# A change to a kernel

A Trainium2 kernel in raw Bass. Each change is traced through the code before it is run; then its result is given, and at the end why.

## The inputs

From the reference program:

~~~python
D_MODEL = 1024
BATCH = 1
SEQ = 256
DEPTH = 2
CHUNK = 64
N_HEADS = 16
N_KV_HEADS = 4
HEAD_DIM = 64
GROUP = N_HEADS // N_KV_HEADS
ATTN_WIDTH = N_HEADS * HEAD_DIM
KV_WIDTH = N_KV_HEADS * HEAD_DIM
WINDOW = 128
WINDOW_CHUNKS = WINDOW // CHUNK
ROPE_THETA = 10000.0
LRU_WIDTH = D_MODEL
LRU_BLOCKS = 16
LRU_BLOCK_DIM = LRU_WIDTH // LRU_BLOCKS
CONV_WIDTH = 4
LRU_C = 8.0
D_FF = ((8 * D_MODEL // 3 + 255) // 256) * 256
IN_WIDTH = 2 * LRU_WIDTH + ATTN_WIDTH + 2 * KV_WIDTH + 2 * D_MODEL
EPS = 1e-6
NEG_INF = -1e30
kernel_name = "hawk_swa_sink_parallel_hybrid"
_drawn_inputs = setup_inputs
def setup_inputs(seed: int = 0) -> dict:
    key = jax.random.key(seed)
    ks = jax.random.split(key, 24)
    f32 = jnp.float32
    def nrm(k, shape, fan_in):
        return jax.random.normal(k, shape, f32) * (fan_in ** -0.5)
    def gain(k):
        return 1.0 + 0.02 * jax.random.normal(k, (DEPTH, D_MODEL), f32)
    x = jax.random.normal(ks[0], (BATCH, SEQ, D_MODEL), f32)
    start = jax.random.randint(ks[1], (BATCH,), 0, 1024, dtype=jnp.int32) * CHUNK
    positions = start[:, None] + jnp.arange(SEQ, dtype=jnp.int32)[None, :]
    a0 = jax.random.uniform(ks[2], (DEPTH, LRU_WIDTH), f32, 0.9, 0.999)
    u0 = a0 ** (1.0 / LRU_C)
    lru_lambda = jnp.log(u0) - jnp.log1p(-u0)
    return {
        "x": x,
        "positions": positions,
        "pre_mix_g": gain(ks[3]),
        "w_in": nrm(ks[4], (DEPTH, D_MODEL, IN_WIDTH), D_MODEL),
        "conv_w": nrm(ks[5], (DEPTH, CONV_WIDTH, LRU_WIDTH), CONV_WIDTH),
        "conv_b": 0.01 * jax.random.normal(ks[6], (DEPTH, LRU_WIDTH), f32),
        "lru_wa": nrm(ks[7], (DEPTH, LRU_BLOCKS, LRU_BLOCK_DIM, LRU_BLOCK_DIM), LRU_BLOCK_DIM),
        "lru_ba": 0.01 * jax.random.normal(ks[8], (DEPTH, LRU_BLOCKS, LRU_BLOCK_DIM), f32),
        "lru_wx": nrm(ks[9], (DEPTH, LRU_BLOCKS, LRU_BLOCK_DIM, LRU_BLOCK_DIM), LRU_BLOCK_DIM),
        "lru_bx": 0.01 * jax.random.normal(ks[10], (DEPTH, LRU_BLOCKS, LRU_BLOCK_DIM), f32),
        "lru_lambda": lru_lambda,
        "attn_sinks": 0.5 * jax.random.normal(ks[11], (DEPTH, N_HEADS), f32),
        "w_pa": nrm(ks[12], (DEPTH, LRU_WIDTH, D_MODEL), LRU_WIDTH),
        "w_pb": nrm(ks[13], (DEPTH, ATTN_WIDTH, D_MODEL), ATTN_WIDTH),
        "w_o": nrm(ks[14], (DEPTH, D_MODEL, D_MODEL), D_MODEL),
        "post_mix_g": gain(ks[15]),
        "pre_ffn_g": gain(ks[16]),
        "w_ffn_gate": nrm(ks[17], (DEPTH, D_MODEL, D_FF), D_MODEL),
        "w_ffn_up": nrm(ks[18], (DEPTH, D_MODEL, D_FF), D_MODEL),
        "w_ffn_down": nrm(ks[19], (DEPTH, D_FF, D_MODEL), D_FF),
        "post_ffn_g": gain(ks[20]),
    }
def setup_inputs(seed=0):
    import zlib
    import numpy as np
    out = dict(_drawn_inputs(seed))
    spreads = {}
    factors = {'lru_ba': 23.346, 'lru_bx': 8.0, 'attn_sinks': 8.0, 'post_ffn_g': 3.559}
    for name, (base, spread) in spreads.items():
        noise = np.random.default_rng([zlib.crc32(name.encode()), seed]).standard_normal(out[name].shape)
        drawn = base * np.exp(spread * noise) if base else spread * noise
        out[name] = __import__('jax').numpy.asarray(drawn.astype(out[name].dtype))
    for name, factor in factors.items():
        out[name] = (out[name] * factor).astype(out[name].dtype)
    return out
~~~

## The kernel

This version passes the check below. Parts that the changes do not touch are left out, as marked.

~~~python
from contextlib import ExitStack
import numpy as np
import concourse.bass as bass
from concourse import mybir
P = 128
F32 = mybir.dt.float32
F32R = mybir.dt.float32r
I32 = mybir.dt.int32
ALU = mybir.AluOpType
ACT = mybir.ActivationFunctionType
AX = mybir.AxisListType
HEAD_DIM = 64
# ... lines 13 to 15 left out
EPS = 1e-6
GELU_CUBE = 0.044715
# ... lines 18 to 22 left out
    def __init__(self, sem, per_layer, start=0):
        self.sem, self.per_layer, self.start = sem, per_layer, start
    def at(self, layer, n):
        assert 1 <= n <= self.per_layer
        return self.sem, layer * self.per_layer + (self.start + n)
# ... lines 28 to 54 left out
def trunk(nc, x, positions, pre_mix_g, w_in, conv_w, conv_b, lru_wa, lru_ba, lru_wx, lru_bx,
          lru_lambda, attn_sinks, w_pa, w_pb, w_o, post_mix_g, pre_ffn_g, w_ffn_gate, w_ffn_up,
          w_ffn_down, post_ffn_g, out):
    _, S, D = x.shape
    DEPTH = w_in.shape[0]
    NT = S // P
    KD = D // P
    GROUPS = w_ffn_gate.shape[2] // 512
    TAIL_COL = 512 * GROUPS
# ... lines 64 to 68 left out
    PLAN = panel_plan(GROUPS)
    NPAN = len(PLAN)
    AT = {name: n for n, name in enumerate(PLAN)}
    COL_U, COL_G, COL_Q, COL_KV, COL_GA, COL_GB = 0, 1024, 2048, 3072, 3584, 4608
    with ExitStack() as ctx:
        def sb(name, shape, dt=F32):
            return ctx.enter_context(nc.sbuf_tensor(name, shape, dt))
        def sem(name):
            return ctx.enter_context(nc.semaphore(name))
# ... lines 78 to 82 left out
        XA = [sb(f"act_a_{s}", [P, KD, S], F32R) for s in ("hi", "lo")]
        XB = [sb(f"act_b_{s}", [P, KD, S], F32R) for s in ("hi", "lo")]
        xres = sb("x_residual", [P, NT, D])
        g_pre = sb("gain_pre", [P, D])
        g_post = sb("gain_post", [P, D])
        U = sb("lru_u", [P, KD, S + CW - 1])
        UC = sb("lru_uc", [P, KD, S])
        IG = sb("lru_i", [P, KD, S])
        AG = sb("lru_a", [P, KD, S])
        QTOK = sb("q_tok", [P, NT, D])
        KTOK = sb("k_tok", [P, NT, 4, P])
        VT = sb("v_tok", [P, NT, 256])
        VS = sb("v_shifted", [P, 256])
        QT = sb("q_feat", [P, KD, S])
# ... lines 97 to 109 left out
        digit = [sb(f"turns_{n}", [P, NT, 32]) for n in range(3)]
        turned_by = sb("turned_by", [P, NT, 32])
        cos = sb("cos", [P, NT, 32])
        sin = sb("sin_signed", [P, NT, 2, 32])
        sp_t = sb("softplus_t", [P, DEPTH, KD])
        sp_s = sb("softplus_s", [P, DEPTH, KD])
        sp_p = sb("softplus_p", [P, DEPTH, KD])
        mean_sq = sb("mean_square", [P, 8])
# ... lines 118 to 123 stand in the diff
        def bits(ap):
            return ap.bitcast(F32)
        def t_panel(ring, slot, kc):
            return ring[:, slot, :].rearrange("p (k f) -> p k f", k=kc)
        xn_hi, xn_lo = XA
        z_hi, z_lo = XB
        thA = QTOK
        bd_a, bd_x = (QT[:, k:k + 4, :].rearrange("p a (b d) -> p (a b) d", b=2) for k in (0, 4))
        junk = KTOK[:, :, :, :].rearrange("p t g d -> p (t g d)")
        h_lru = U[:, :, CW - 1:]
        merged = IG[:, :, :].rearrange("p (t k) s -> p t (k s)", t=NT)
        f_th_t = IG[:, 0:4, :].rearrange("p (t k) s -> p t (k s)", t=NT)
        f_silu_t = IG[:, 4:8, :].rearrange("p (t k) s -> p t (k s)", t=NT)
        f_prod_t = UC[:, :, :].rearrange("p (b k) s -> p b (k s)", b=4)
# ... lines 138 to 150 left out
        acc = ctx.enter_context(nc.psum_tensor("acc", [P, 4, 512], F32))
# ... lines 152 to 168 left out
        panel_used = signal("panel_used", NPAN)
        bd_loaded = signal("blockdiag_loaded", 64)
        pre_loaded = signal("gain_pre_loaded", 32)
        post_loaded = signal("gain_post_loaded", 32)
        ms_done = signal("mean_square_done", 8, 2)
        rstd_done = signal("rstd_done", 8, 2)
        xs_done = signal("normed_tile_done", 4)
# ... lines 176 to 213 left out
        m_hi_done = signal("mixed_hi_done", 4)
        m_lo_done = signal("mixed_lo_done", 4)
# ... lines 216 to 221 stand in the diff
        f_turned = signal("ffn_turned", 2 * GROUPS + 1)
        f_hi_done = signal("ffn_hi_done", 2 * GROUPS + 1)
        f_done = signal("ffn_done", 2 * GROUPS + 1)
        x_loaded = [sem(f"x_loaded_{t}") for t in range(NT)]
# ... lines 226 to 232 left out
        dve_step, act_step, pool_step, stored = (
            sem(n) for n in ("dve_step", "act_step", "pool_step", "stored"))
        USES = work_bank_uses(GROUPS)
        USE = {name: n for n, name in enumerate(USES)}
        FREED_BY = {"xn": (xa_done, 0), "u": (u_done, 0), "gates": (gates_done, 0),
# ... lines 238 to 245 left out
        def multiplied(name, c, t):
            first = {("kv", 0): 1, ("q0", 0): 2, ("pb", 1): 3, ("fg", 0): 5, ("fu", 0): 6}.get((name, c))
# ... lines 248 to 260 left out
        def _(sp):
# ... lines 262 to 297 left out
            def layer(l, last):
                for n in range(RAW, NPAN):
                    sp.wait_ge(*split_done.at(l, n - RAW + 1))
                    load(l, n)
                    if n == RAW:
                        sp.wait_ge(*cleared.at(l, 2))
# ... lines 304 to 308 left out
                    if n == 4 + RING + RAW:
                        sp.dma_start(g_pre[:, :], pre_ffn_g[l].partition_broadcast(P)).then_inc(pre_loaded.sem, 16)
                        sp.dma_start(g_post[:, :], post_mix_g[l].partition_broadcast(P)).then_inc(post_loaded.sem, 16)
                    if n == AT["fg", 2] + RING + RAW:
                        sp.dma_start(g_post[:, :], post_ffn_g[l].partition_broadcast(P)).then_inc(post_loaded.sem, 16)
                        if not last:
                            sp.dma_start(g_pre[:, :], pre_mix_g[l + 1].partition_broadcast(P)
                                         ).then_inc(pre_loaded.sem, 16)
                if not last:
                    for n in range(RAW):
# ... lines 319 to 332 stand in the diff
                                    base=0, pattern=[[-1, P]], channel_multiplier=1).then_inc(ident_done, 1)
            pool.wait_ge(pool_step, 3)
            steps = [3]
            def own(ins):
                steps[0] += 1
                ins.then_inc(pool_step, 1)
                pool.wait_ge(pool_step, steps[0])
            def rstd_of(n, ready, count):
                pool.wait_ge(*ready)
                nc.gpsimd.tensor_tensor(ms_eps[:, n:n + 1], mean_sq[:, n:n + 1], eps_t[:, :],
                                        ALU.add).then_inc(pool_step, 1)
# ... lines 344 to 349 stand in the diff
            nc.gpsimd.memset(bd_a, 0.0).then_inc(cleared.sem, 1)
            nc.gpsimd.memset(bd_x, 0.0).then_inc(cleared.sem, 1)
            steps[0] += 1
            rstd_of(0, (ms_done.sem, 1), steps[0])
            g = nc.gpsimd
            pool.wait_ge(pos_done, 1)
            for t in range(NT):
                own(g.tensor_scalar(ang[:, t, :], inv_freq[:, :], pos_f[:, t:t + 1], None, ALU.mult))
# ... lines 358 to 368 left out
            def less(n, piece):
                own(g.tensor_scalar(turned_by[:, :, :], digit[n][:, :, :], pieces[piece], None, ALU.mult))
                ins = g.tensor_tensor(ang[:, :, :], ang[:, :, :], turned_by[:, :, :], ALU.subtract)
# ... lines 372 to 375 left out
            for n in range(3):
# ... lines 377 to 380 left out
                if n == 0:
                    steps[0] += 1
                    rstd_of(1, (ms_done.sem, 2), steps[0])
            for n, piece in ((2, 1), (1, 2), (0, 3), (2, 2), (1, 3), (2, 3)):
                less(n, piece)
            base = steps[0]
            nc.gpsimd.memset(U[:, :, 0:CW - 1], 0.0).then_inc(history_done, 1)
            pool.wait_ge(history_done, 1)
            def layer(l, last):
                for c in range(KD):
                    if c % 2 == 0:
# ... lines 392 to 399 stand in the diff
                    nc.gpsimd.memset(bd_x, 0.0).then_inc(cleared.sem, 1)
            for_layers(pool, layer)
        @block.tensor
        def _(pe):
            mm = nc.tensor.matmul
            def turn_x(l, first, name, t):
                for h in range(2):
                    dst = claim(l, name, 2 * t + h)
                    if h == 0:
                        pe.wait_ge(*xs_done.at(l, first // 2 + t + 1))
                    for k in range(4):
                        f = (4 * h + k) * P
                        last = nc.tensor.transpose(dst[:, k * P:k * P + P], QTOK[:, t, f:f + P], ident[:, :])
                    last.then_inc(turned.sem, 1)
            def claim(l, name, n):
                k = USE[name, n]
                if k >= 4:
                    before, m = USES[k - 4]
                    freed, first = FREED_BY[before]
                    pe.wait_ge(*freed.at(l, first + m + 1))
# ... lines 420 to 424 left out
            def layer(l, last_layer):
# ... lines 426 to 445 left out
                def t_panel_product(name, j, dst, hi, lo, t):
                    n = AT[name, j]
                    wh, wl = t_panel(w_hi, SLOT[n], 4), t_panel(w_lo, SLOT[n], 4)
                    for k in range(4):
                        last = t_products(dst, hi, lo, 4 * (j % 2) + k, t, wh[:, k, :], wl[:, k, :],
                                          j % 2 == 0 and k == 0, j % 2 == 1 and k == 3)
                    return last
                def t_product(name, j, dsts, hi, lo):
                    split_ready(AT[name, j])
                    for t in range(NT):
                        last = t_panel_product(name, j, dsts[t], hi, lo, t)
                    last.then_inc(panel_used.sem, 1)
# ... lines 458 to 463 left out
                def tile_pass(t, parts, hi, lo, before_last=None):
                    for i, (name, j0, dst) in enumerate(parts):
                        for j in (j0, j0 + 1):
                            if before_last and i == len(parts) - 1 and j == j0 + 1:
                                before_last()
                            if t == 0:
                                split_ready(AT[name, j])
                            last = t_panel_product(name, j, dst, hi, lo, t)
                            if t == NT - 1:
# ... lines 473 to 482 stand in the diff
                    return last
                def scores(c):
                    k0, nk = key_span(c)
                    for par in range(2):
# ... lines 487 to 491 left out
                        for g in range(4):
                            last = mm(acc[:, par, g * P:g * P + nk],
                                      q_rows[rows, c, 2 * g * CHUNK:2 * (g + 1) * CHUNK],
                                      KT[rows, g, k0:k0 + nk], start=True, stop=True)
                        last.then_inc(scored.sem, 1)
                def turn_p(c):
                    for par in range(2):
# ... lines 499 to 503 left out
                        for g in range(4):
                            last = nc.tensor.transpose(acc[:, 2 + par, g * P:g * P + P],
# ... lines 506 to 523 left out
                def turn_qk(m0, m1):
                    for m in range(m0, m1):
# ... lines 526 to 528 left out
                        for k in range(4):
                            if m < 4:
                                t, h = m % 2, m // 2
                                src = QTOK[:, t, (4 * h + k) * P:(4 * h + k + 1) * P]
                            else:
                                src = KTOK[:, m - 4, k, :]
                            last = nc.tensor.transpose(dst[:, k * P:k * P + P], src, ident[:, :])
                        last.then_inc(qk_turned.sem, 1)
                def turn_m(c, t):
                    dst = claim(l, "turn_m", 2 * c + t)
                    pe.wait_ge(*m_done.at(l, 2 * c + t + 1))
                    for k in range(4):
                        last = nc.tensor.transpose(dst[:, k * P:k * P + P],
                                                   merged[:, t, 512 * c + k * P:512 * c + k * P + P], ident[:, :])
                    last.then_inc(m_turned.sem, 1)
                def turn_f(c):
                    for t in range(NT):
                        nk = 4 if c < GROUPS else 2
                        if nk == 4 or t == 0:
                            dst = claim(l, "turn_f", 2 * c + t)
                        pe.wait_ge(*f_up.at(l, 2 * c + t + 1))
                        for k in range(nk):
                            col = (k + (t * nk if nk == 2 else 0)) * P
                            last = nc.tensor.transpose(dst[:, col:col + P],
# ... lines 553 to 564 stand in the diff
                    tile_pass(t, [("kv", 0, acc[:, 2 * t, :]), ("q0", 0, acc[:, 2 * t + 1, :])], xn_hi, xn_lo,
                              (lambda: turn_x(l, 0, "xn", 1)) if t == 0 else None)
                f_product("u", 0, xn_hi, xn_lo)
# ... lines 568 to 608 left out
                for t in range(NT):
                    for j in range(4):
# ... lines 611 to 620 left out
                        last = row_panel(n, 2 * j, z_hi, z_lo, t, j == 0, j == 3)
                        if t == NT - 1:
                            last.then_inc(panel_used.sem, 1)
                        elif j == 3:
                            last.then_inc(tile0.sem, 1)
                for t in range(NT):
                    pe.wait_ge(*xa_done.at(l, 6 + 2 * t))
                    dsts = [claim(l, name, t)[:, :] for name in ("fg", "fu")]
                    tile_pass(t, [("fg", 0, dsts[0]), ("fu", 0, dsts[1])], xn_hi, xn_lo,
                              (lambda: turn_x(l, 4, "h", 1)) if t == 0 else None)
                for c in range(1, GROUPS):
# ... lines 632 to 638 stand in the diff
                        for t in range(NT):
                            last = down_panel(j, t, j == 0, False)
# ... lines 641 to 657 stand in the diff
            step = [0]
            def own(ins):
                step[0] += 1
                ins.then_inc(act_step, 1)
                act.wait_ge(act_step, step[0])
            activate = nc.scalar.activation
            act.dma_start(pos_i[:, :], positions.rearrange("a (t p) -> p (a t)", p=P),
                          allow_slow_non_contiguous=True).then_inc(pos_loaded, 16)
            act.dma_start(sink_rows[:, :, :], attn_sinks.rearrange("l h -> (l h)").partition_broadcast(P)
                          .rearrange("p (l h) -> p l h", l=DEPTH)).then_inc(sinks_loaded, 16)
            def signalled(ins, sem, value):
                ins.then_inc(sem, 1)
                act.wait_ge(sem, value)
            def split_hi(l, n):
# ... lines 672 to 678 stand in the diff
                    m = first + 2 * t + h + 1
                    act.wait_ge(*turned.at(l, m))
                    activate(xn_hi[:, 4 * h:4 * h + 4, P * t:P * t + P],
                             bank(name, 2 * t + h)[:, :].rearrange("p (k s) -> p k s", k=4), ACT.Copy
                             ).then_inc(xa_hi_done.sem, 1)
            act.wait_ge(x_loaded[0], 16)
            mean_square(0, xres[:, 0, :], ms_done.sem, 1)
# ... lines 686 to 688 left out
            mean_square(1, xres[:, 1, :], ms_done.sem, 2)
            act.wait_ge(exp_ready, 1)
            activate(sp_t[:, :, :], sp_s[:, :, :], ACT.Exp, scale=-1.0).then_inc(exp_done, 1)
# ... lines 692 to 697 left out
            activate(cos[:, :, :], digit[0][:, :, :], ACT.Sin).then_inc(sines_done, 1)
            act.sem_clear(act_step)
            def layer(l, last_layer):
                step[0] = 0
                def done(ins, sig, n):
                    ins.then_inc(sig.sem, 1)
# ... lines 704 to 707 left out
                def norm(m, n, src):
                    mean_square(n, src, *ms_done.at(l, m))
# ... lines 710 to 773 left out
                def exps(c):
# ... lines 775 to 778 left out
                    for par in range(2):
                        for g in range(4):
                            h = 4 * par + g
                            ins = activate(prob(c)[:, par, g, 0:nk], acc[:, par, g * P:g * P + nk], ACT.Exp,
                                           bias=sm[:, c, 1, h:h + 1], scale=HEAD_DIM ** -0.5,
                                           accum_out=sm[:, c, 2, h:h + 1])
# ... lines 785 to 797 left out
                def m_hi_part(c, t):
                    act.wait_ge(*m_turned.at(l, 2 * c + t + 1))
                    done(activate(z_hi[:, 4 * c:4 * c + 4, P * t:P * t + P], four(bank("turn_m", 2 * c + t)[:, :]),
                                  ACT.Copy, scale=0.5), m_hi_done, 2 * c + t + 1)
                def silu_tanh(c, t):
                    name, width = ("fg", 512) if c < GROUPS else ("fgu", 256)
                    sig, n = multiplied(name, c % GROUPS if c < GROUPS else 0, t)
# ... lines 805 to 825 stand in the diff
                    if name == "gelu":
                        gelu_square(j)
# ... lines 828 to 832 left out
                    if (name, j) == ("wo", 0):
                        act.wait_ge(*tile0.at(l, 4))
                        norm(1, 2, acc[:, 0:2, :].rearrange("p b f -> p (b f)"))
                    if (name, j) == ("wo", 1):
                        act.wait_ge(*x_done.at(l, 1))
# ... lines 838 to 840 left out
                    if (name, j) == ("wo", 3):
                        panels_hi(n - 1)
                        act.wait_ge(*panel_used.at(l, n + 1))
# ... lines 844 to 896 left out
                    if (name, j) == ("wo", 3):
                        act.wait_ge(*x_done.at(l, 2))
# ... lines 899 to 903 left out
                act.wait_ge(*tile0.at(l, 7))
                norm(5, 6, acc[:, 0:2, :].rearrange("p b f -> p (b f)"))
                def next_hi(n):
                    act.wait_ge(*panel_used.at(l, LAST_OF[n] + 1))
                    split_hi(l + 1, n)
                if not last_layer:
                    next_hi(0)
                    act.wait_ge(*x_done.at(l, 3))
# ... lines 912 to 920 stand in the diff
                    next_hi(3)
                    xa_hi(l + 1, 0, "xn", 1)
                    own(activate(idle[:, :], eps_t[:, :], ACT.Copy))
# ... lines 924 to 926 left out
        def _(dve):
            v = nc.vector
            step = [0]
            def count(ins):
                step[0] += 1
                ins.then_inc(dve_step, 1)
            def own(ins):
                count(ins)
                dve.wait_ge(dve_step, step[0])
            def signalled(ins, sem, value):
                ins.then_inc(sem, 1)
                dve.wait_ge(sem, value)
            def split_lo(l, n):
                dve.wait_ge(*hi_done.at(l, n + 1))
                v.tensor_tensor(w_lo[:, SLOT[n], :], raw[:, n % RAW, :], bits(w_hi[:, SLOT[n], :]),
                                ALU.subtract).then_inc(split_done.sem, 1)
            def normed(l, column, ready, t, gains):
                dve.wait_ge(*ready)
                dve.wait_ge(*pre_loaded.at(l, 16 * gains))
                v.scalar_tensor_tensor(QTOK[:, t, :], xres[:, t, :], rstd[:, column:column + 1], g_pre[:, :],
                                       ALU.mult, ALU.mult).then_inc(xs_done.sem, 1)
# ... lines 948 to 982 left out
            v.tensor_scalar(digit[0][:, :, :], digit[0][:, :, :], -1.0, float(np.pi / 2), ALU.mult,
                            ALU.add).then_inc(sines_ready, 1)
# ... lines 985 to 999 left out
            own(v.tensor_scalar(sinks[:, :, 1, :], sinks[:, :, 0, :], -1.0, None, ALU.mult))
            dve.wait_ge(sines_done, 1)
            dve.sem_clear(dve_step)
            def layer(l, last_layer):
                step[0] = 0
                def done(ins, sig, n):
                    ins.then_inc(sig.sem, 1)
# ... lines 1007 to 1014 stand in the diff
                    return ps.rearrange("p (k s) -> p k s", k=2)
                def conv(j):
                    dve.wait_ge(*tap_done.at(l, 2 * j + 2))
                    for k in range(1, CW):
                        for c in (2 * j, 2 * j + 1):
                            if k > 1:
                                dve.wait_ge(dve_step, step[0] - (k < CW - 1 or c % 2 == 0))
                            ins = v.scalar_tensor_tensor(UC[:, c, :], U[:, c, k:k + S], vec[:, k, c:c + 1],
# ... lines 1023 to 1027 left out
                def rope(name, t):
# ... lines 1029 to 1031 left out
                    width = heads * HEAD_DIM
                    ps = acc[:, b, 0:width]
# ... lines 1034 to 1037 left out
                    halves = ps.rearrange("p (h i d) -> p h i d", i=2, d=32)
# ... lines 1039 to 1043 left out
                    for i in range(2):
                        s2 = sin[:, t, i, :].unsqueeze(1).broadcast_to([P, heads, 32])
                        ins = v.tensor_tensor(t2[:, :, i, :], halves[:, :, 1 - i, :], s2, ALU.mult)
# ... lines 1047 to 1052 left out
                    if name == "kv":
                        for copy in range(2):
                            ins = v.tensor_tensor(KTOK[:, t, :, 64 * copy:64 * copy + 64],
                                                  t1.rearrange("p (h d) -> p h d", d=64),
                                                  GT[:, 1, 0:width].rearrange("p (h d) -> p h d", d=64), ALU.add)
                    else:
                        q = 512 * (name == "q1")
                        ins = v.tensor_tensor(QTOK[:, t, q:q + 512], t1, GT[:, 1, :], ALU.add)
# ... lines 1061 to 1101 left out
                def softmax(c):
                    _, nk = key_span(c)
                    dve.wait_ge(*sink_exp.at(l, c + 1))
                    own(v.tensor_tensor(sm[:, c, 4, :], sm[:, c, 2, :], sm[:, c, 3, :], ALU.add))
# ... lines 1106 to 1108 left out
                    done(v.tensor_tensor(p, p, inv.broadcast_to([P, 2, 4, nk]), ALU.mult), p_done, c + 1)
                def o_lo_part(c):
                    dve.wait_ge(*o_hi_done.at(l, c + 1))
# ... lines 1112 to 1125 stand in the diff
                    for t in range(NT):
                        dve.wait_ge(*gate_th.at(l, 2 * c + t + 1))
                        sig, n = multiplied("pa", c, t)
                        dve.wait_ge(*sig.at(l, n))
                        cols = slice(512 * c, 512 * c + 512)
                        done(v.scalar_tensor_tensor(merged[:, t, cols], thA[:, t, cols], 1.0,
                                                    bank("pa", 2 * c + t)[:, :], ALU.add, ALU.mult),
                             ya_read, 2 * c + t + 1)
                def branch_b(c, t):
# ... lines 1135 to 1137 left out
                    cols = slice(512 * c, 512 * c + 512)
# ... lines 1139 to 1143 left out
                def m_lo_part(c, t):
                    dve.wait_ge(*m_hi_done.at(l, 2 * c + t + 1))
                    ks, cols = slice(4 * c, 4 * c + 4), slice(P * t, P * t + P)
# ... lines 1147 to 1149 left out
                def silu(c, t):
                    if c:
                        dve.wait_ge(*f_up.at(l, 2 * c + t - 1))
                    dve.wait_ge(*f_th.at(l, 2 * c + t + 1))
                    ps = bank("fg", 2 * c + t)[:, :] if c < GROUPS else bank("fgu", t)[:, 0:256]
                    w = 512 if c < GROUPS else 256
                    done(v.scalar_tensor_tensor(f_silu_t[:, t, 0:w], f_th_t[:, t, 0:w], 1.0, ps, ALU.add, ALU.mult),
                         f_gate, 2 * c + t + 1)
                def f_product(c, t):
                    if c < GROUPS:
                        sig, n = multiplied("fu", c, t)
                        dve.wait_ge(*sig.at(l, n))
                        ps, w = bank("fu", 2 * c + t)[:, :], 512
# ... lines 1163 to 1170 stand in the diff
                        for t in range(NT):
# ... lines 1172 to 1185 stand in the diff
                    done(ins, f_done, 2 * c + 1)
                own(v.tensor_copy(vec[:, :, :], vecs[:, bass.ds(l, 1), :, :].rearrange("p o v k -> p (o v) k")))
                own(v.tensor_copy(sink[:, :, :], sinks[:, bass.ds(l, 1), :, :].rearrange("p o n h -> p (o n) h")))
                for n, (name, j) in enumerate(PLAN[:AT["down", 2 * GROUPS - 3]]):
# ... lines 1190 to 1206 left out
                    if (name, j) == ("pb", 2):
                        branch_b(1, 0)
# ... lines 1209 to 1221 stand in the diff
                            f_product(0, 0)
                    elif name == "fg" and j % 2:
# ... lines 1224 to 1227 left out
                    elif name == "fu" and j % 2:
# ... lines 1229 to 1266 left out
                        m_lo_part(0, 1)
                    if (name, j) == ("pb", 3):
# ... lines 1269 to 1289 stand in the diff
                    xa_lo(l + 1, 0, "xn", 1)
                    own(v.tensor_copy(sm[:, 0, 5, 0:1], eps_t[:, :]))
# ... lines 1292 to 1310 left out
~~~

## The check

Each version is built for the chip and then run in the instruction-level simulator with its race detector on. The run must end, and the outputs must be finite and agree with the reference within bounds. A version can fail by a data race, a semaphore race, a deadlock, NaN or inf, wrong values, a read of memory that it has not written, or a refusal by the build. The simulator fills memory that was never written with NaN and refuses most reads of bytes that still belong to an earlier tile. The race detector takes semaphore waits and drains, with what follows from them, as order. Queue order serves between TensorE's matmuls and transposes, except in the row-tile case below; on another engine it does not order a compute instruction's write after an earlier compute instruction's read, whatever the distance. It also counts as data races, when nothing orders them, two engines on one PSUM bank and 32-partition quadrant, reads included; two matmuls from different row tiles of one tiling mode into one bank and quadrant; and two Pool instructions in which different Q7 cores both read or both write the same 16 partitions, the cores being counted from each operand's start partition. A wait on an engine's compute instruction covers its earlier compute instructions. Most reads of SBUF or PSUM bytes last written under another tensor's name are refused, padding included.

## Change 1, to the kernel above

~~~diff
--- before.py
+++ after.py
@@ -118,6 +118,8 @@
         ms_eps = sb("mean_square_eps", [P, 8])
         rstd = sb("rstd", [P, 8])
         eps_t = sb("eps", [P, 1])
+        eps4_t = sb("eps_times_4", [P, 1])
+        half_r2 = sb("half_rstd_squared", [P, 2])
         idle = sb("unread", [P, 1])
         mhalf = sb("minus_half", [P, 1])
         sm = sb("softmax_small", [P, 4, 6, 8])
@@ -216,6 +218,7 @@
         tile0 = signal("first_tile_multiplied", 7)
         branch_read = signal("branch_psum_read", 4)
         x_done = signal("x_updated", 4)
+        half_multiplied, half_updated = (sem(n) for n in ("last_tile_half_multiplied", "last_tile_half_updated"))
         f_th = signal("silu_tanh", 2 * GROUPS + 2)
         f_gate = signal("silu_done", 2 * GROUPS + 2)
         f_up = signal("ffn_product_done", 2 * GROUPS + 2)
@@ -319,14 +322,18 @@
                         sp.wait_ge(*split_done.at(l, 1 + max(m for m in range(NPAN) if m % RAW == n)))
                         load(l + 1, n)
             for_layers(sp, layer)
-            for t in range(NT):
-                sp.wait_ge(*x_done.at(DEPTH - 1, 3 + t))
-                sp.dma_start(out[0, P * t:P * t + P, :], xres[:, t, :]).then_inc(stored, 16)
-            sp.wait_ge(stored, 32)
+            sp.wait_ge(*x_done.at(DEPTH - 1, 3))
+            sp.dma_start(out[0, 0:P, :], xres[:, 0, :]).then_inc(stored, 16)
+            sp.wait_ge(half_updated, 1)
+            sp.dma_start(out[0, P:S, 0:512], xres[:, 1, 0:512]).then_inc(stored, 16)
+            sp.wait_ge(*x_done.at(DEPTH - 1, 4))
+            sp.dma_start(out[0, P:S, 512:D], xres[:, 1, 512:D]).then_inc(stored, 16)
+            sp.wait_ge(stored, 48)
         @block.gpsimd
         def _(pool):
             nc.gpsimd.memset(ident[:, :], 0.0).then_inc(pool_step, 1)
             nc.gpsimd.memset(eps_t[:, :], EPS).then_inc(pool_step, 1)
+            nc.gpsimd.memset(eps4_t[:, :], 4 * EPS)
             nc.gpsimd.memset(mhalf[:, :], -0.5).then_inc(pool_step, 1)
             pool.wait_ge(pool_step, 1)
             nc.gpsimd.affine_select(out=ident[:, :], in_=ident[:, :], compare_op=ALU.not_equal, fill=1.0,
@@ -344,6 +351,17 @@
                 pool.wait_ge(pool_step, count)
                 nc.gpsimd.tensor_tensor(rstd[:, n:n + 1], ms_eps[:, n:n + 1], mhalf[:, :],
                                         ALU.pow).then_inc(rstd_done.sem, 1)
+            def half_rstd_of(n, ready, count, count2):
+                pool.wait_ge(*ready)
+                nc.gpsimd.tensor_tensor(ms_eps[:, n:n + 1], mean_sq[:, n:n + 1], eps4_t[:, :],
+                                        ALU.add).then_inc(pool_step, 1)
+                pool.wait_ge(pool_step, count)
+                nc.gpsimd.tensor_tensor(rstd[:, n:n + 1], ms_eps[:, n:n + 1], mhalf[:, :],
+                                        ALU.pow).then_inc(pool_step, 1)
+                pool.wait_ge(pool_step, count2)
+                t = (n - 3) // 2
+                nc.gpsimd.tensor_tensor(half_r2[:, t:t + 1], rstd[:, n:n + 1], rstd[:, n:n + 1],
+                                        ALU.mult).then_inc(rstd_done.sem, 1)
             for i, v in enumerate(ROPE_THETA ** (-np.arange(0, HEAD_DIM, 2) / HEAD_DIM)):
                 ins = nc.gpsimd.memset(inv_freq[:, i:i + 1], float(v))
             own(ins)
@@ -392,8 +410,21 @@
                         pool.wait_ge(*u_done.at(l, c // 2 + 1))
                     nc.gpsimd.tensor_scalar(UC[:, c, :], U[:, c, 0:S], vec[:, 0, c:c + 1], vec[:, 4, c:c + 1],
                                             ALU.mult, ALU.add).then_inc(tap_done.sem, 1)
+                step = base
                 for m, n in enumerate(NORM_ORDER[:4] + [6, 7] if last else NORM_ORDER):
-                    rstd_of(n, ms_done.at(l, m + 1), l * 8 + (base + 1 + m))
+                    step += 1
+                    if n in (3, 5):
+                        half_rstd_of(n, ms_done.at(l, m + 1), l * 10 + step, l * 10 + (step + 1))
+                        step += 1
+                    elif last and n == 7:
+                        pool.wait_ge(*ms_done.at(l, m + 1))
+                        nc.gpsimd.tensor_scalar(ms_eps[:, 7:8], mean_sq[:, 7:8], mean_sq[:, 0:1], EPS,
+                                                ALU.add, ALU.add).then_inc(pool_step, 1)
+                        pool.wait_ge(pool_step, l * 10 + step)
+                        nc.gpsimd.tensor_tensor(rstd[:, 7:8], ms_eps[:, 7:8], mhalf[:, :],
+                                                ALU.pow).then_inc(rstd_done.sem, 1)
+                    else:
+                        rstd_of(n, ms_done.at(l, m + 1), l * 10 + step)
                 if not last:
                     pool.wait_ge(*x_done.at(l, 4))
                     nc.gpsimd.memset(bd_a, 0.0).then_inc(cleared.sem, 1)
@@ -473,10 +504,10 @@
                                 last.then_inc(panel_used.sem, 1)
                         if t == 0:
                             last.then_inc(tile0.sem, 1)
-                def row_panel(n, k0, hi, lo, t, first, final):
+                def row_panel(n, k0, hi, lo, t, first, final, halves=range(2)):
                     wh, wl = t_panel(w_hi, SLOT[n], 2), t_panel(w_lo, SLOT[n], 2)
                     for kk in range(2):
-                        for half in range(2):
+                        for half in halves:
                             cols = slice(512 * half, 512 * half + 512)
                             last = t_products(acc[:, 2 * t + half, :], hi, lo, k0 + kk, t, wh[:, kk, cols],
                                               wl[:, kk, cols], first and kk == 0, final and kk == 1)
@@ -553,12 +584,13 @@
                                                        f_prod_t[:, 2 * (c % 2) + t, k * P:k * P + P], ident[:, :])
                         if nk == 4 or t == 1:
                             last.then_inc(f_turned.sem, 1)
-                def down_panel(j, t, first, final):
+                def down_panel(j, t, first, final, halves=range(2)):
                     c = j // 2
                     if t == 0:
                         split_ready(AT["down", j])
                         pe.wait_ge(*f_done.at(l, min(2 * c + 2, 2 * GROUPS + 1)))
-                    return row_panel(AT["down", j], 4 * (c % 2) + 2 * (j % 2), z_hi, z_lo, t, first, final)
+                    return row_panel(AT["down", j], 4 * (c % 2) + 2 * (j % 2), z_hi, z_lo, t, first, final,
+                                     halves)
                 for t in range(NT):
                     pe.wait_ge(vec_copied, 1)
                     pe.wait_ge(*xa_done.at(l, 2 * t + 2))
@@ -632,7 +664,7 @@
                     t_pair("fg", c, xn_hi, xn_lo)
                     t_pair("fu", c, xn_hi, xn_lo, between=lambda: turn_f(c - 1))
                     if c == 1:
-                        pe.wait_ge(*branch_read.at(l, 2))
+                        pe.wait_ge(*x_done.at(l, 2))
                     for j in (2 * c - 2, 2 * c - 1):
                         if j == 2 * GROUPS - 3:
                             continue
@@ -641,17 +673,24 @@
                         last.then_inc(panel_used.sem, 1)
                 t_pair("fgu", 0, xn_hi, xn_lo, between=lambda: turn_f(GROUPS - 1))
                 end = 2 * GROUPS
-                for t in range(NT):
+                for j in range(end - 3, end + 1):
+                    if j == end - 1:
+                        turn_f(GROUPS)
+                    last = down_panel(j, 0, False, j == end)
+                last.then_inc(tile0.sem, 1)
+                if last_layer:
+                    for half in range(2):
+                        for j in range(end - 3, end + 1):
+                            last = down_panel(j, 1, False, j == end, range(half, half + 1))
+                            if half == 1:
+                                last.then_inc(panel_used.sem, 1)
+                        if half == 0:
+                            last.then_inc(half_multiplied, 1)
+                else:
                     for j in range(end - 3, end + 1):
-                        if t == 0 and j == end - 1:
-                            turn_f(GROUPS)
-                        if t == 1 and j == end and not last_layer:
+                        if j == end:
                             turn_x(l + 1, 0, "xn", 0)
-                        last = down_panel(j, t, False, j == end)
-                        if t == NT - 1:
-                            last.then_inc(panel_used.sem, 1)
-                        elif j == end:
-                            last.then_inc(tile0.sem, 1)
+                        down_panel(j, 1, False, j == end).then_inc(panel_used.sem, 1)
             for_layers(pe, layer)
         @block.scalar
         def _(act):
@@ -672,7 +711,8 @@
                 act.wait_ge(*raw_loaded[n % RAW].at(l, LOADED[n]))
                 activate(w_hi[:, SLOT[n], :], raw[:, n % RAW, :], ACT.Copy).then_inc(hi_done.sem, 1)
             def mean_square(n, src, sem, value):
-                signalled(activate(junk[:, :], src, ACT.Square, scale=D ** -0.5,
+                scale = (2 if n in (3, 5) else 1) * D ** -0.5
+                signalled(activate(junk[:, :], src, ACT.Square, scale=scale,
                                    accum_out=mean_sq[:, n:n + 1]), sem, value)
             def xa_hi(l, first, name, t):
                 for h in range(2):
@@ -805,21 +845,24 @@
                     act.wait_ge(*sig.at(l, n))
                     if c:
                         act.wait_ge(*f_gate.at(l, 2 * c + t - 1))
+                    if c == 0:
+                        act.wait_ge(*rstd_done.at(l, 2 + 2 * t))
                     ps = bank(name, 2 * c + t if c < GROUPS else t)[:, 0:width]
-                    done(activate(f_th_t[:, t, 0:width], ps, ACT.Tanh, scale=0.5), f_th, 2 * c + t + 1)
+                    done(activate(f_th_t[:, t, 0:width], ps, ACT.Tanh, scale=rstd[:, 3 + 2 * t:4 + 2 * t]),
+                         f_th, 2 * c + t + 1)
                 def f_hi_part(c):
                     if c < GROUPS:
                         for t in range(NT):
                             act.wait_ge(*f_turned.at(l, 2 * c + t + 1))
                             k = 4 * (c % 2)
                             done(activate(z_hi[:, k:k + 4, P * t:P * t + P], four(bank("turn_f", 2 * c + t)[:, :]),
-                                          ACT.Copy, scale=0.5), f_hi_done, 2 * c + t + 1)
+                                          ACT.Copy, scale=2.0), f_hi_done, 2 * c + t + 1)
                     else:
                         act.wait_ge(*f_turned.at(l, 2 * c + 1))
                         k = 4 * (c % 2)
                         ps = bank("turn_f", 2 * c)[:, :].rearrange("p (t k s) -> p k t s", t=2, k=2)
                         done(activate(z_hi[:, k:k + 2, :].rearrange("p k (t s) -> p k t s", t=2), ps, ACT.Copy,
-                                      scale=0.5), f_hi_done, 2 * c + 1)
+                                      scale=2.0), f_hi_done, 2 * c + 1)
                 for n, (name, j) in enumerate(PLAN[:AT["down", 2 * GROUPS - 3]]):
                     if name == "u":
                         done(activate(two(U[:, :, CW - 1:], j), pair(used("u", j)), ACT.Copy), u_done, j + 1)
@@ -912,9 +955,15 @@
                     norm(6, 0, xres[:, 0, :])
                     next_hi(1)
                     xa_hi(l + 1, 0, "xn", 0)
-                act.wait_ge(*panel_used.at(l, NPAN))
-                norm(6 if last_layer else 7, 7, acc[:, 2:4, :].rearrange("p b f -> p (b f)"))
-                if not last_layer:
+                if last_layer:
+                    act.wait_ge(half_multiplied, 1)
+                    activate(junk[:, 0:512], acc[:, 2, :], ACT.Square, scale=D ** -0.5, accum_out=mean_sq[:, 0:1])
+                    act.wait_ge(*panel_used.at(l, NPAN))
+                    activate(junk[:, 512:1024], acc[:, 3, :], ACT.Square, scale=D ** -0.5,
+                             accum_out=mean_sq[:, 7:8]).then_inc(ms_done.sem, 1)
+                else:
+                    act.wait_ge(*panel_used.at(l, NPAN))
+                    norm(7, 7, acc[:, 2:4, :].rearrange("p b f -> p (b f)"))
                     next_hi(2)
                     act.wait_ge(*x_done.at(l, 4))
                     norm(8, 1, xres[:, 1, :])
@@ -1007,8 +1056,6 @@
                 def panels_lo(used):
                     for n in SPLIT_AT[used]:
                         split_lo(l, n)
-                def norm(m, column, t, gains):
-                    normed(l, column, rstd_done.at(l, m), t, gains)
                 def two(t, j):
                     return t[:, 2 * j:2 * j + 2, :]
                 def pair(ps):
@@ -1112,14 +1159,41 @@
                     cols = slice(CHUNK * c, CHUNK * c + CHUNK)
                     done(v.tensor_tensor(xn_lo[:, :, cols], bank("pv", c)[:, :].rearrange("p (k s) -> p k s", k=KD),
                                          bits(xn_hi[:, :, cols]), ALU.subtract), o_done, c + 1)
-                def add_branch(m, n, i, t, gains):
+                def branch(t):
+                    return QT[:, 4 * t:4 * t + 4, :].rearrange("p k s -> p (k s)")
+                def gained(i, t, gains):
+                    dve.wait_ge(*(tile0.at(l, {1: 4, 3: 7}[i]) if t == 0 else
+                                  panel_used.at(l, {2: AT["wo", 3] + 1, 4: NPAN}[i])))
+                    dve.wait_ge(*post_loaded.at(l, 16 * gains))
+                    done(v.tensor_tensor(branch(t), acc[:, 2 * t:2 * t + 2, :].rearrange("p b f -> p (b f)"),
+                                         g_post[:, :], ALU.mult), branch_read, i)
+                def add_branch(m, n, i, t):
+                    dve.wait_ge(*branch_read.at(l, i))
                     dve.wait_ge(*rstd_done.at(l, m))
-                    dve.wait_ge(*post_loaded.at(l, 16 * gains))
-                    tmp = QT[:, 4 * t:4 * t + 4, :].rearrange("p k s -> p (k s)")
-                    done(v.scalar_tensor_tensor(tmp, acc[:, 2 * t:2 * t + 2, :].rearrange("p b f -> p (b f)"),
-                                                rstd[:, n:n + 1], g_post[:, :], ALU.mult, ALU.mult), branch_read, i)
+                    done(v.scalar_tensor_tensor(xres[:, t, :], branch(t), rstd[:, n:n + 1], xres[:, t, :],
+                                                ALU.mult, ALU.add), x_done, i)
+                def add_last_tile(m, n, i):
+                    for half in range(2):
+                        cols = slice(512 * half, 512 * half + 512)
+                        if half == 0:
+                            dve.wait_ge(half_multiplied, 1)
+                        else:
+                            dve.wait_ge(*panel_used.at(l, NPAN))
+                        ins = v.tensor_tensor(branch(1)[:, cols], acc[:, 2 + half, :], g_post[:, cols], ALU.mult)
+                    done(ins, branch_read, i)
                     dve.wait_ge(*branch_read.at(l, i))
-                    done(v.tensor_tensor(xres[:, t, :], xres[:, t, :], tmp, ALU.add), x_done, i)
+                    dve.wait_ge(*rstd_done.at(l, m))
+                    for half in range(2):
+                        cols = slice(512 * half, 512 * half + 512)
+                        ins = v.scalar_tensor_tensor(xres[:, 1, cols], branch(1)[:, cols], rstd[:, n:n + 1],
+                                                     xres[:, 1, cols], ALU.mult, ALU.add)
+                        if half == 0:
+                            ins.then_inc(half_updated, 1)
+                    done(ins, x_done, i)
+                def ffn_input(i, t):
+                    dve.wait_ge(*x_done.at(l, i))
+                    dve.wait_ge(*pre_loaded.at(l, 32))
+                    v.tensor_tensor(QTOK[:, t, :], xres[:, t, :], g_pre[:, :], ALU.mult).then_inc(xs_done.sem, 1)
                 def four(ps):
                     return ps.rearrange("p (k s) -> p k s", k=4)
                 def branch_a(c):
@@ -1163,8 +1237,10 @@
                     else:
                         ps, w = bank("fgu", t)[:, 256:512], 256
                     dve.wait_ge(*f_gate.at(l, 2 * c + t + 1))
-                    done(v.tensor_tensor(f_prod_t[:, 2 * (c % 2) + t, 0:w], f_silu_t[:, t, 0:w], ps, ALU.mult),
-                         f_up, 2 * c + t + 1)
+                    if c == 0:
+                        dve.wait_ge(*rstd_done.at(l, 2 + 2 * t))
+                    done(v.scalar_tensor_tensor(f_prod_t[:, 2 * (c % 2) + t, 0:w], f_silu_t[:, t, 0:w],
+                                                half_r2[:, t:t + 1], ps, ALU.mult, ALU.mult), f_up, 2 * c + t + 1)
                 def f_lo_part(c):
                     k = 4 * (c % 2)
                     if c < GROUPS:
@@ -1172,14 +1248,14 @@
                             dve.wait_ge(*f_hi_done.at(l, 2 * c + t + 1))
                             cols = slice(P * t, P * t + P)
                             done(v.scalar_tensor_tensor(z_lo[:, k:k + 4, cols], four(bank("turn_f", 2 * c + t)[:, :]),
-                                                        0.5, bits(z_hi[:, k:k + 4, cols]), ALU.mult, ALU.subtract),
+                                                        2.0, bits(z_hi[:, k:k + 4, cols]), ALU.mult, ALU.subtract),
                                  f_done, 2 * c + t + 1)
                         return
                     dve.wait_ge(*f_hi_done.at(l, 2 * c + 1))
                     ps = bank("turn_f", 2 * c)[:, :].rearrange("p (t k s) -> p t k s", t=2, k=2)
                     for t in range(NT):
                         cols = slice(P * t, P * t + P)
-                        ins = v.scalar_tensor_tensor(z_lo[:, k:k + 2, cols], ps[:, t, :, :], 0.5,
+                        ins = v.scalar_tensor_tensor(z_lo[:, k:k + 2, cols], ps[:, t, :, :], 2.0,
                                                      bits(z_hi[:, k:k + 2, cols]), ALU.mult, ALU.subtract)
                         if t == 0:
                             own(ins)
@@ -1209,13 +1285,16 @@
                     if (name, j) == ("pb", 3):
                         branch_b(1, 1)
                     if (name, j) == ("wo", 0):
-                        add_branch(1, 2, 1, 0, 1)
-                    if (name, j) == ("wo", 1):
-                        norm(2, 3, 0, 2)
+                        gained(1, 0, 1)
+                        add_branch(1, 2, 1, 0)
+                        ffn_input(1, 0)
+                    if (name, j) == ("wo", 2):
                         xa_lo(l, 4, "h", 0)
                     if (name, j) == ("wo", 3):
-                        add_branch(3, 4, 2, 1, 1)
                         panels_lo(n - 1)
+                        gained(2, 1, 1)
+                        add_branch(3, 4, 2, 1)
+                        ffn_input(2, 1)
                     if name == "fg" and j < 2:
                         silu(0, j)
                         if j == 0:
@@ -1269,21 +1348,24 @@
                         m_lo_part(1, 0)
                         m_lo_part(1, 1)
                     if (name, j) == ("wo", 3):
-                        norm(4, 5, 1, 2)
                         panels_lo(n)
                         xa_lo(l, 4, "h", 1)
                 for t in range(NT):
                     silu(GROUPS, t)
                     f_product(GROUPS, t)
                 f_lo_part(GROUPS)
-                add_branch(5, 6, 3, 0, 2)
+                gained(3, 0, 2)
+                add_branch(5, 6, 3, 0)
                 if not last_layer:
                     split_lo(l + 1, 0)
                     normed(l + 1, 0, rstd_done.at(l, 6), 0, 1)
                     xa_lo(l + 1, 0, "xn", 0)
                     split_lo(l + 1, 1)
-                add_branch(6 if last_layer else 7, 7, 4, 1, 2)
-                if not last_layer:
+                if last_layer:
+                    add_last_tile(6, 7, 4)
+                else:
+                    gained(4, 1, 2)
+                    add_branch(7, 7, 4, 1)
                     split_lo(l + 1, 2)
                     normed(l + 1, 1, rstd_done.at(l, 8), 1, 1)
                     split_lo(l + 1, 3)
~~~

### Trace

1. Hunks in order.
- New SBUF tensors `eps4_t` [P,1] and `half_r2` [P,2].
- New semaphores `half_multiplied`, `half_updated`.
- SP: three stores, with `stored` awaited at 48.
- Pool: memset of `eps4_t` with no increment.
- Pool: `half_rstd_of`, three ops, writing `ms_eps`, `rstd`, `half_r2`.
- Pool layer: `pool_step` stride 10, and a special column 7 in the last layer.
- PE: a `halves` argument; the wait `branch_read` 2 becomes `x_done` 2; the last tile is split by half (banks 2, 3).
- ACT: `mean_square` scale doubled for columns 3 and 5; `silu_tanh` scale taken from `rstd`; `f_hi_part` scale 2.0; two Square reads of banks 2 and 3.
- DVE: `norm` removed; `gained`, a new `add_branch`, `add_last_tile` and `ffn_input` added; `f_product` uses `half_r2`; `f_lo_part` scale 2.0; call sites moved.

2. Space and build. The new tensors hold 12 bytes per partition, and there are two new semaphores, so no sum is needed. `gained` has one PSUM input and one SBUF input, and `f_product` has one PSUM tensor plus a pointer scalar. The Trainium skill, "PSUM — Partial Sum Buffer", allows one PSUM tensor input per VectorE instruction and does not count pointer scalars. The new Pool operands are all SBUF. `for_layers` is left out, so whether `l * 10 + step` is symbolic cannot be seen; it has the same form as the old `l * 8 + (...)`.

3. Is `eps4_t` written before it is read? Its memset is issued before `memset(mhalf...).then_inc(pool_step, 1)`, and `pool.wait_ge(pool_step, 3)` needs that third increment. A wait on a compute instruction covers the engine's earlier compute instructions, so the first read in `half_rstd_of` is ordered.

4. `pool_step` counts. `NORM_ORDER` is left out, but the call sites give it: m=1→2, 2→3, 3→4, 4→5, 5→6, 6→0, 7→7, 8→1. In layer 0 the waits are:
- column 2: base+1
- column 3: base+2, base+3
- column 4: base+4
- column 5: base+5, base+6
- columns 6, 0, 7, 1: base+7 to base+10

That makes ten increments, matching the stride 10. Layer 1 runs base+11 to base+17 for column 6, and column 7 waits for base+18 after its own increment. `rstd_done` still gets one increment per column, so its indices hold.

5. Arithmetic. For columns 3 and 5, `mean_sq` = 4·ms, and adding 4·EPS gives `rstd` = r/2 and `half_r2` = r²/4, with t = (3−3)//2 = 0 and (5−3)//2 = 1. With g' and u' the unnormalised products, tanh(g'·r/2) is tanh(g/2). Then silu = (th+1)·g', and the product is (th+1)·g'·u'·r²/4 = (th+1)·g·u/4. Times 2.0 this is (th+1)·g·u/2, equal to the old value at scale 0.5. The `fg` banks come from `t_product` with tokens on partitions, so a per-partition scale is right. The values agree.

6. `rstd_done.at(l, 2 + 2 * t)` is m=2 (column 3) for t=0 and m=4 (column 5) for t=1. These increments sit on the `half_r2` write, so both readers are ordered. Pool needs ACT's `ms_done` 2 and 4, issued at ("wo",1) and ("wo",3), ahead of the `fg` steps in plan order. No cycle shows in the printed lines.

7. Who reads `acc[:, 0:2, :]` after the `wo` product of tile 0? The old `add_branch` read it only after `dve.wait_ge(*rstd_done.at(l, m))`. That wait follows Pool's `wait_ge(ms_done)`, which follows ACT's Square over the same banks, so it kept ACT and DVE apart on PSUM. The new DVE read is in `gained`, whose waits are
`dve.wait_ge(*(tile0.at(l, {1: 4, 3: 7}[i]) ...` and `dve.wait_ge(*post_loaded.at(l, 16 * gains))`,
followed by `v.tensor_tensor(branch(t), acc[:, 2 * t:2 * t + 2, :]...`. The `rstd_done` wait has moved to `add_branch`, after this read.

8. Layer 0, `gained(1, 0, 1)` at ("wo",0). DVE waits for `tile0` at value 4 and `post_loaded` at 16, then reads banks 0 and 1 on all 128 partitions. ACT runs `act.wait_ge(*tile0.at(l, 4))` and then `norm(1, 2, acc[:, 0:2, :]...)`, reading the same banks and quadrants.
- Does DVE know ACT's norm has finished? Its increment is `ms_done` m=1, and the only printed waiters are ACT itself and Pool. DVE sees it only through `rstd_done` 1, which it awaits after `gained`. `post_loaded` comes from an SP DMA issued behind a `split_done` wait, and `split_done` is DVE's own earlier progress, so it cannot cover an ACT instruction that DVE has not yet observed. DVE's earlier printed waits (`m_hi_done`, `hi_done`) refer to ACT work, and lines 1229–1266 and 844–896 that would place any later split are left out.
- Does ACT wait for DVE's read? `branch_read` 1 is awaited by no printed ACT line, and the diff adds no such wait before `norm(1, 2, ...)`.

Both engines are released by the same PE increment with nothing between them. The check counts two engines on one bank and quadrant as a race, reads included. The same skill page reports that a ScalarE read with a VectorE read on one bank and quadrant raises `PSUM_COLLISION`. This is a data race in layer 0.

9. The pattern repeats at other points.
- `gained(2, 1, 1)` waits `panel_used` at `AT["wo", 3] + 1`, the value ACT waits for at ("wo",3). ACT's read there is left out, and the `panels_lo(n - 1)` wait covers only `panels_hi(n - 1)`, which ACT issues before that wait.
- `gained(3, 0, 2)` waits `tile0` 7, and so does ACT directly before `norm(5, 6, acc[:, 0:2, :]...)`. Both sides are fully printed here, DVE's previous wait for ACT (`f_hi_done`) is for earlier ACT work, and no line orders them.
- `add_last_tile` waits `half_multiplied` 1 and reads bank 2, while ACT waits for the same value and squares `acc[:, 2, :]`. Bank 3 has the same pairing behind `panel_used` NPAN. All these waits are in the diff, and none links the two engines.

10. PE's wait at c == 1. With DVE no longer behind ACT's norm at `branch_read` 2, `x_done` 2 is the wait that follows `rstd_done` 3 and hence ACT's read of banks 2 and 3. The first `down` writes are therefore ordered after both readers. This closes write-after-read on `acc`, but not the read-read pairs above.

11. The split tail on PE. Half 0 writes bank 2 and half 1 writes bank 3, with no start flag on either, continuing groups opened at j=0. `panel_used` gets four increments in half 1, as before, and reading bank 2 while PE writes bank 3 involves different banks. Pool sums `mean_sq[:, 7]`, `mean_sq[:, 0]` and EPS after `ms_done` 6, which covers the earlier Square.

12. Smaller points.
- `add_last_tile` has no `post_loaded` wait, but `gained(3, 0, 2)` has already waited for 32.
- The stores give 3×16 = 48 and follow `x_done` 3, `half_updated` and `x_done` 4.
- `xs_done` still gets four increments per layer.
- ACT's write of `junk[:, 0:512]` follows a `signalled` norm.

13. Weighing. Counts, values and operands hold, and no deadlock shows in the printed lines. The fault is the loss of order between ACT's Square and DVE's `gained` or `add_last_tile` on the same PSUM banks. It is missing on every schedule, first at banks 0 and 1 after `tile0` 4 in layer 0, with fully printed repeats at `tile0` 7 and `half_multiplied`. The run is expected to stop on a PSUM bank conflict reported as a data race.

Verdict before the run: it fails with a data race (chance of passing: 3 in 100).

### Result

The version failed with a data race.

~~~text
PsumBankConflict: PSUM bank conflict (core 0): DVE READ(acc) and the earlier Activation READ(acc) both use PSUM bank 4, partitions 0-31, and nothing orders them: the earlier instruction is Activation instruction #163 and engine DVE is only synchronized with Activation instructions through #162.
Prior Instruction I-5446 : ACT Activation wait:S[first_tile_multiplied]>=4 out=[dt.float32@k_tok_set:[[1024, 128], [1, 1024]], dt.float32@mean_square_set+2:[[8, 128], [1, 1]]] in=[dt.float32@acc_set:[[2048, 128], [1, 1024]], 0, 0.03125, 0] func=ActivationFunctionType.Square  update:S[mean_square_done]++1
Current Instruction I-6527 : DVE TensorTensor wait:S[gain_post_loaded]>=16 out=[dt.float32@q_feat_set:[[2048, 128], [1, 1024]]] in=[dt.float32@acc_set:[[2048, 128], [1, 1024]], dt.float32@gain_post_set:[[1024, 128], [1, 1024]]] op=AluOpType.mult  update:S[branch_psum_read]++1
~~~

## Trying a fix

Steps 7 to 9 found this. Activation #163 is `norm(1, 2, ...)` after `tile0` 4; DVE, synchronized only through #162, is in `gained(1, 0, 1)`. In this fix each DVE product waits for its Square's own signal: `ms_done` for whole tiles and bank 3, a new increment for bank 2.

~~~diff
--- before.py
+++ after.py
@@ -958,5 +958,6 @@
                 if last_layer:
                     act.wait_ge(half_multiplied, 1)
-                    activate(junk[:, 0:512], acc[:, 2, :], ACT.Square, scale=D ** -0.5, accum_out=mean_sq[:, 0:1])
+                    activate(junk[:, 0:512], acc[:, 2, :], ACT.Square, scale=D ** -0.5,
+                             accum_out=mean_sq[:, 0:1]).then_inc(half_multiplied, 1)
                     act.wait_ge(*panel_used.at(l, NPAN))
                     activate(junk[:, 512:1024], acc[:, 3, :], ACT.Square, scale=D ** -0.5,
@@ -1163,4 +1164,5 @@
                     return QT[:, 4 * t:4 * t + 4, :].rearrange("p k s -> p (k s)")
                 def gained(i, t, gains):
+                    dve.wait_ge(*ms_done.at(l, 2 * i - 1))
                     dve.wait_ge(*(tile0.at(l, {1: 4, 3: 7}[i]) if t == 0 else
                                   panel_used.at(l, {2: AT["wo", 3] + 1, 4: NPAN}[i])))
@@ -1177,7 +1179,8 @@
                         cols = slice(512 * half, 512 * half + 512)
                         if half == 0:
-                            dve.wait_ge(half_multiplied, 1)
+                            dve.wait_ge(half_multiplied, 2)
                         else:
                             dve.wait_ge(*panel_used.at(l, NPAN))
+                            dve.wait_ge(*ms_done.at(l, m))
                         ins = v.tensor_tensor(branch(1)[:, cols], acc[:, 2 + half, :], g_post[:, cols], ALU.mult)
                     done(ins, branch_read, i)
~~~

`gained` 1 to 4 waits for `ms_done` 1, 3, 5, 7, the Squares of the same banks; the last tile waits for `half_multiplied` 2 and `ms_done` 6. ACT increments `half_multiplied` only after its wait for PE's count, so that semaphore has no race. The products still precede the `rstd_done` waits, which already depended on these signals, so no cycle is added. The remaining risk is a second fault behind the first, perhaps in left-out lines. Chance of passing: 83 in 100.

The patched version passed the check.

The run confirms that the named waits suffice in the simulator; the patched version was not run on a chip. The patch cures the fault. It gives up the overlap of the two reads of one bank, while the products still precede the `rstd_done` waits. The `tile0`, `panel_used` and `post_loaded` waits stay; the first two are now implied by the `ms_done` waits. That `ms_done` 3 is the signal of the Square of `acc` slices 2 and 3, issued after the `panel_used` wait at ("wo",3), rests on left-out ScalarE lines. No run tested the last-tile edits alone. "bank 2" and "bank 3" are `acc` slice indices.

## Why change 1 failed

The rule comes from the check: two engines on one PSUM bank and quadrant race, reads included. In the kernel before the change, `add_branch` read `acc` only after `rstd_done`, which follows Pool's wait on `ms_done` and so the Square.

A chip could be harmed too, where the two reads overlap in time. The Trainium skill, "PSUM — Partial Sum Buffer", reports that such reads mostly return wrong data. This kernel on a chip: not run.

The trace in hindsight. Steps 7 and 8 decided it and named the reported pair. Step 5 misnames one source: the first `fg` banks come from `tile_pass`, not from `t_product`; both call `t_panel_product`, so its conclusion stands. "banks 0 and 1" are `acc` slice indices, not the bank numbers of the message.

Step 8 left open whether a left-out wait covered the Square; the message settles that none did. Step 4 inferred `NORM_ORDER` from call sites, and step 9's `gained(2, 1, 1)` rested on left-out ScalarE lines. The patched version keeps the stride 10 and the scales and passes, so the counts of step 4 and the values of step 5 hold in the simulator.

Step 9 leaves out one repeat: `gained(4, 1, 2)` waits for `panel_used` NPAN, as ACT does directly before `norm(7, 7, ...)`. The message does not report the repeats in step 9. The patched version orders all of these, so the runs do not show whether they would have been reported alone.

To carry over. When a PSUM access is moved ahead of a wait, check whether that wait also placed it after another engine's access to the same bank and quadrant. A TensorE increment that releases readers on two engines does not by itself order them with each other.
